# A change to a kernel

A Trainium2 kernel in Tile for eight cores. Each change is traced through the code before it is run; then its result is given, and at the end why.

## The inputs

From the reference program:

~~~python
D_MODEL = 1024
BATCH = 1
SEQ = 256
DEPTH = 1
GRID_W = 64
CTX_LEN = 256
HEAD_DIM = 64
A_HEADS = 8
A_KV_HEADS = 2
A_GROUP = A_HEADS // A_KV_HEADS
WINDOW = 128
BLOCK = 128
A_SCALE = HEAD_DIM ** -0.5
MLA_HEADS = 8
MLA_NOPE = 64
MLA_ROPE = 32
MLA_V = 64
MLA_Q_LORA = 384
MLA_KV_LORA = 256
MLA_SCALE = (MLA_NOPE + MLA_ROPE) ** -0.5
A_Q_W = A_HEADS * HEAD_DIM
A_KV_W = A_KV_HEADS * HEAD_DIM
PROJ_SPLITS = (A_Q_W, A_Q_W + A_KV_W, A_Q_W + 2 * A_KV_W, A_Q_W + 2 * A_KV_W + MLA_Q_LORA,
               A_Q_W + 2 * A_KV_W + MLA_Q_LORA + MLA_KV_LORA)
PROJ_WIDTH = A_Q_W + 2 * A_KV_W + MLA_Q_LORA + MLA_KV_LORA + MLA_ROPE
MIX_WIDTH = A_HEADS * HEAD_DIM + MLA_HEADS * MLA_V
N_EXPERTS = 32
TOP_K = 4
D_FF = 1024
SWIGLU_LIMIT = 7.0
SWIGLU_ALPHA = 1.702
MOE_BLOCK = 256
ROPE_BASE = 10000.0
EPS = 1e-6
NEG_INF = -1e30
kernel_name = 'hybrid_swa_mla_moe_dit_layer'
_drawn_inputs = setup_float32
def setup_float32(seed: int = 0) -> dict:
    key = jax.random.key(0)
    ks = jax.random.split(key, 24)
    f32 = jnp.float32
    L, D = DEPTH, D_MODEL
    def nrm(k, shape, scale):
        return jax.random.normal(k, shape, f32) * scale
    return {
        'x': nrm(ks[0], (BATCH, SEQ, D), 1.0),
        'c': nrm(ks[1], (BATCH, D), 1.0),
        'ctx': nrm(ks[2], (BATCH, CTX_LEN, D), 1.0),
        'c_ctx': nrm(ks[3], (D,), 1.0),
        'w_ada': nrm(ks[4], (L, D, 6 * D), 0.5 * D ** -0.5),
        'b_ada': nrm(ks[5], (L, 6 * D), 0.02),
        'g_mix_pre': 1.0 + nrm(ks[6], (L, D), 0.1),
        'g_mix_post': 1.0 + nrm(ks[7], (L, D), 0.1),
        'w_in': nrm(ks[8], (L, D, PROJ_WIDTH), D ** -0.5),
        'sink': nrm(ks[9], (L, A_HEADS), 1.0),
        'g_q_a': 1.0 + nrm(ks[10], (L, MLA_Q_LORA), 0.1),
        'w_uq': nrm(ks[11], (L, MLA_Q_LORA, MLA_HEADS * (MLA_NOPE + MLA_ROPE)), MLA_Q_LORA ** -0.5),
        'g_kv_a': 1.0 + nrm(ks[12], (L, MLA_KV_LORA), 0.1),
        'w_ukv': nrm(ks[13], (L, MLA_KV_LORA, MLA_HEADS * (MLA_NOPE + MLA_V)), MLA_KV_LORA ** -0.5),
        'w_o': nrm(ks[14], (L, MIX_WIDTH, D), MIX_WIDTH ** -0.5),
        'g_ffn_pre': 1.0 + nrm(ks[15], (L, D), 0.1),
        'g_ffn_post': 1.0 + nrm(ks[16], (L, D), 0.1),
        'w_router': nrm(ks[17], (L, D, N_EXPERTS), D ** -0.5),
        'b_router': nrm(ks[18], (L, N_EXPERTS), 0.01),
        'w_gate_up': nrm(ks[19], (L, N_EXPERTS, D, 2 * D_FF), D ** -0.5),
        'b_gate_up': nrm(ks[20], (L, N_EXPERTS, 2 * D_FF), 0.02),
        'w_down': nrm(ks[21], (L, N_EXPERTS, D_FF, D), D_FF ** -0.5),
        'b_down': nrm(ks[22], (L, N_EXPERTS, D), 0.02),
    }
def setup_float32(seed=0):
    import zlib
    import numpy as np
    out = dict(_drawn_inputs(seed))
    spreads = {}
    factors = {'sink': 8.0, 'b_gate_up': 8.0, 'b_down': 8.0, 'g_q_a': 3.477, 'b_router': 4.927}
    for name, (base, spread) in spreads.items():
        noise = np.random.default_rng([zlib.crc32(name.encode()), seed]).standard_normal(out[name].shape)
        drawn = base * np.exp(spread * noise) if base else spread * noise
        out[name] = jnp.asarray(drawn.astype(out[name].dtype))
    for name, factor in factors.items():
        out[name] = (out[name] * factor).astype(out[name].dtype)
    return out
def setup_inputs():
    return {k: jnp.asarray(v).astype(jnp.bfloat16) for k, v in setup_float32(0).items()}
~~~

## The kernel

This version passes the check below.

~~~python
import numpy as np
import ml_dtypes
import concourse.bass as bass
from concourse import mybir
ACTF = mybir.ActivationFunctionType
ALU = mybir.AluOpType
AX = mybir.AxisListType
BF = mybir.dt.bfloat16
F32 = mybir.dt.float32
EPS = 1e-6
A_SCALE = 64 ** -0.5
B_SCALE = 96 ** -0.5
GROUPS = [list(range(8))]
CAP = 64
SLOW = 96
RING = 16
def input_shard_spec():
    r8 = ("core_a", "core_b", "hbm")
    return {
        "x": (None, r8, None),
        "ctx": (None, r8, None),
        "w_ada": (None, None, r8),
        "b_ada": (None, r8),
        "sink": (None, r8),
        "w_uq": (None, None, r8),
        "w_ukv": (None, None, r8),
        "w_gate_up": (None, r8, None, None),
        "b_gate_up": (None, r8, None),
        "w_down": (None, r8, None, None),
        "b_down": (None, r8, None),
    }
def _rope_tables():
    def ang(rot):
        row = np.repeat(np.arange(4, dtype=np.float32), 64)
        col = np.tile(np.arange(64, dtype=np.float32), 4)
        q = rot // 4
        inv = (10000.0 ** (-np.arange(q, dtype=np.float32) / q)).astype(np.float32)
        a = np.concatenate([row[:, None] * inv, col[:, None] * inv], axis=-1)
        return np.cos(a).T, np.sin(a).T
    ca, sa = ang(64)
    cb, sb = ang(32)
    one = np.ones((64, 256), np.float32)
    tab_a = np.concatenate([ca, ca, -sa, sa], axis=0)
    tab_b = np.concatenate([one, cb, cb, -sb, sb], axis=0)
    return np.concatenate([tab_a, tab_b], axis=1).astype(np.float32)
def _consts():
    i = np.arange(128)
    pa = ((i[:, None] - i[None, :]) % 64 == 0) * 1.0
    pb = ((i[:, None] >= 64) & (i[None, :] >= 64) & ((i[:, None] - i[None, :]) % 32 == 0)) * 1.0
    up = (i[:, None] < i[None, :]) * 1.0
    m0 = np.where(i[None, :] <= i[:, None], 0.0, -1e30)
    m1 = np.where(i[None, :] >= i[:, None], 0.0, -1e30)
    return np.concatenate([pa, pb, m0, m1, up], axis=1).astype(ml_dtypes.bfloat16)
def _blocks():
    blk = np.zeros((8, 512))
    for r in range(8):
        blk[r, r * 64:(r + 1) * 64] = 1.0
    return blk.astype(ml_dtypes.bfloat16)
def kernel(tc, ins, outs):
    nc = tc.nc
    out = outs[0]
    PE, DVE, ACT, POOL, SP = nc.tensor, nc.vector, nc.scalar, nc.gpsimd, nc.sync
    def sync_dep(later, earlier, why):
        tc.add_manual_dep(later.ins, earlier.ins.name,
                          mybir.DependencyInfo(mybir.DependencyClass.Sync, mybir.DependencyReason.DATA), reason=why)
    def mm(o, l, r, start, stop):
        return PE.matmul(o, l, r, start=start, stop=stop, skip_group_check=True)
    tabs_d = nc.inline_tensor(_rope_tables(), name="rope_tabs")
    cst_d = nc.inline_tensor(_consts(), name="const_mats")
    blk_d = nc.inline_tensor(_blocks(), name="block_rows")
    cp = tc.sbuf_pool(name="const", bufs=1)
    pool = cp.__enter__()
    pp_cm = tc.psum_pool(name="ps", bufs=7)
    pp = pp_cm.__enter__()
    pw_cm = tc.psum_pool(name="psw", bufs=1)
    pw = pw_cm.__enter__()
    wp_cm = tc.sbuf_pool(name="wring", bufs=1)
    wp = wp_cm.__enter__()
    def bank(name):
        return pp.tile([128, 512], F32, name=name, tag="b")
    def bank16(name):
        return pp.tile([128, 1024], BF, name=name, tag="b")
    p0_cm = tc.sbuf_pool(name="ph0", bufs=1)
    p0 = p0_cm.__enter__()
    p1_cm = tc.sbuf_pool(name="ph1", bufs=1)
    p1 = p1_cm.__enter__()
    epst = pool.tile([128, 1], F32, name="epst")
    DVE.memset(epst[:], EPS)
    warm = pool.tile([128, 1], F32, name="warm")
    ACT.activation(warm[:], epst[:], ACTF.Sqrt)
    xt = pool.tile([64, 1024], BF, name="xt")
    wada = p1.tile([128, 8, 768], BF, name="wada")
    wada_src = ins["w_ada"][0].rearrange("(k p) f -> p k f", p=128)
    crow = p1.tile([16, 128], BF, name="crow")
    SP.dma_start(out=xt[0:32, :], in_=ins["x"][0])
    ACT.dma_start(out=xt[32:64, :], in_=ins["ctx"][0])
    SP.dma_start(out=crow[0:8, :], in_=ins["c"][0].rearrange("(k p) -> k p", p=128))
    ACT.dma_start(out=crow[8:16, :], in_=ins["c_ctx"][:].rearrange("(k p) -> k p", p=128))
    for g in range(4):
        SP.dma_start(out=wada[:, 2 * g:2 * g + 2, :], in_=wada_src[:, 2 * g:2 * g + 2, :])
    bada = p1.tile([1, 768], BF, name="bada")
    SP.dma_start(out=bada[:], in_=ins["b_ada"][:, :])
    grow = p1.tile([40, 128], BF, name="grow")
    ofs = 0
    gofs = {}
    for nme, n in (("g_mix_pre", 8), ("g_mix_post", 8), ("g_ffn_pre", 8), ("g_ffn_post", 8), ("g_q_a", 3), ("g_kv_a", 2)):
        gofs[nme] = ofs
        SP.dma_start(out=grow[ofs:ofs + n, :], in_=ins[nme][0].rearrange("(k p) -> k p", p=128))
        ofs += n
    NR = ofs
    pid_sp = SP.partition_id()
    pid_pe = PE.partition_id()
    pid_dve = DVE.partition_id()
    onest = pool.tile([128, 128], BF, name="ones")
    POOL.memset(onest[:], 1.0)
    ones = onest[:]
    idx = pool.tile([128, 128], F32, name="idx")
    POOL.iota(idx[:], [[1, 128]], base=0, channel_multiplier=-1, allow_small_or_imprecise_dtypes=True)
    identt = pool.tile([128, 128], BF, name="ident")
    DVE.tensor_scalar(identt[:], idx[:], 0.0, None, ALU.is_equal)
    ident = identt[:]
    iot = pool.tile([128, CAP], F32, name="iot")
    POOL.iota(iot[:], [[1, CAP]], base=-1000, channel_multiplier=0, allow_small_or_imprecise_dtypes=True)
    sinkf_t = pool.tile([128, 1], F32, name="sinkf")
    own = pool.tile([128, 32], F32, name="own")
    DVE.memset(own[:], 0.0)
    DVE.memset(own[:, bass.ds(pid_dve * 4, 4)], 1.0)
    def rsq(o, i_, scale):
        ACT.activation(o, i_, ACTF.Sqrt, bias=epst[0:o.shape[0], 0:1], scale=scale)
        DVE.reciprocal(o, o)
    busy = [pw.tile([128, 512], F32, name="busy", tag="w")]
    fill = pool.tile([128, 256], BF, name="fill")
    POOL.memset(fill[:], 0.0)
    def keep_busy(n, rhs=None):
        for _ in range(n):
            mm(busy[0][:, 0:256], fill[:, 0:128], fill[:] if rhs is None else rhs, True, True)
    ms_cm = tc.manual_schedule(engines={mybir.EngineType.PE, mybir.EngineType.Activation, mybir.EngineType.DVE, mybir.EngineType.Pool})
    ms_cm.__enter__()
    tk = p0.tile([128, 512], BF, name="tk")
    tv = p0.tile([128, 512], BF, name="tv")
    va = p0.tile([128, 4, 128], BF, name="va")
    vb = p0.tile([128, 4, 128], BF, name="vb")
    ss = pool.tile([64, 2], F32, name="ss")
    xn = p1.tile([64, 1024], BF, name="xn")
    ACT.activation(xn[:, 0:512], xt[:, 0:512], ACTF.Square, accum_out=ss[:, 0:1])
    DVE.scalar_tensor_tensor(xn[:, 512:1024], xt[:, 512:1024], 1.0, xt[:, 512:1024], ALU.mult, ALU.mult, accum_out=ss[:, 1:2])
    s1 = pool.tile([64, 1], F32, name="s1")
    DVE.tensor_tensor(s1[:], ss[:, 0:1], ss[:, 1:2], ALU.add)
    rx = pool.tile([64, 1], F32, name="rx")
    rsq(rx[:], s1[:], 1.0 / 1024)
    DVE.tensor_scalar(xn[:], xt[:], rx[:, 0:1], None, ALU.mult)
    keep_busy(15)
    xp0 = bank16("xp0")
    for k in range(8):
        PE.transpose(xp0[:, 64 * k:64 * (k + 1)], xn[:, 128 * k:128 * (k + 1)], ident[0:64, 0:64])
    xmsg = p1.tile([128, 512], BF, name="xmsg")
    DVE.tensor_copy(xmsg[:], xp0[:, 0:512])
    xall = p1.tile([128, 8, 512], BF, name="xall")
    trc = bank16("trc")
    PE.transpose(trc[:, 0:16], crow[:], ident[0:16, 0:16])
    ccol = pool.tile([128, 16], F32, name="ccol")
    DVE.tensor_copy(ccol[:], trc[:, 0:16])
    th = pool.tile([128, 16], F32, name="th")
    ACT.activation(th[:], ccol[:], ACTF.Tanh, scale=0.5)
    sc = pool.tile([128, 16], BF, name="sc")
    DVE.tensor_scalar(th[:], th[:], 0.5, 0.5, ALU.mult, ALU.add)
    DVE.tensor_tensor(sc[:], ccol[:], th[:], ALU.mult)
    mps = bank("mps")
    scv = sc[:].rearrange("p (a k) -> p k a", a=2)
    for k in range(8):
        for i in range(6):
            mm(mps[:, 2 * i:2 * i + 2], wada[:, k, 128 * i:128 * (i + 1)], scv[:, k, :], k == 0 and i == 0, False)
    for i in range(6):
        mm(mps[:, 2 * i:2 * i + 2], bada[0:1, 128 * i:128 * (i + 1)], ones[0:1, 0:2], False, True)
    mown = pool.tile([128, 12], F32, name="mown")
    mcopy = DVE.tensor_copy(mown[:], mps[:, 0:12])
    mall = pool.tile([128, 8, 12], F32, name="mall")
    with tc.collective(replica_groups=GROUPS, shared_outs=[xall[:], mall[:]], sems=2) as cc:
        inc = cc.remote_dma_broadcast_einops(xall[:], xmsg[:], remote_sem=cc.sems[0], repeat="R p f -> S p R f")
        inc2 = cc.remote_dma_broadcast_einops(mall[:], mown[:], remote_sem=cc.sems[1], repeat="R p f -> S p R f")
        cc.wait_inc(cc.sems[0], inc, acquire=[xall[:]])
        cc.wait_inc(cc.sems[1], inc2, acquire=[mall[:]])
    identf = pool.tile([32, 32], F32, name="identf")
    def staged(dst, src):
        sync_dep(SP.dma_start(out=dst, in_=src), mcopy, "after the modulation exchange")
    wi = ins["w_in"][0].rearrange("(k p) f -> p k f", p=128)
    wlat = p0.tile([128, 8, 128], BF, name="wlat")
    staged(wlat[:], wi[:, :, bass.ds(((pid_sp + 3) % 5) * 128 + 768, 128)])
    wk = p0.tile([128, 8, 128], BF, name="wk")
    staged(wk[:, :, 0:64], wi[:, :, bass.ds((pid_sp // 4) * 64 + 512, 64)])
    wq = p0.tile([128, 8, 128], BF, name="wq")
    staged(wq[:, :, 0:64], wi[:, :, bass.ds(pid_sp * 64, 64)])
    tabs = p0.tile([128, 512], F32, name="tabs")
    tab_a, tab_b = tabs[:, 0:256], tabs[:, 256:512]
    staged(tabs[:], tabs_d[:])
    cst = pool.tile([128, 640], BF, name="cst")
    staged(cst[:], cst_d[:])
    pa, pb, m0, m1, upm = [cst[:, 128 * i:128 * (i + 1)] for i in range(5)]
    wv = p0.tile([128, 8, 128], BF, name="wv")
    staged(wv[:, :, 0:64], wi[:, :, bass.ds((pid_sp // 4) * 64 + 640, 64)])
    staged(wv[:, :, 64:96], wi[:, :, 1408:1440])
    sink = pool.tile([128, 1], BF, name="sink")
    staged(sink[:], ins["sink"][0:1, 0:1].to_broadcast([128, 1]))
    wukv = p0.tile([128, 2, 128], BF, name="wukv")
    staged(wukv[:], ins["w_ukv"][0].rearrange("(k p) f -> p k f", p=128))
    wuq = p0.tile([128, 3, 128], BF, name="wuq")
    staged(wuq[:, :, 0:96], ins["w_uq"][0].rearrange("(k p) f -> p k f", p=128))
    trg = bank16("trg")
    PE.transpose(trg[:, 0:NR], grow[0:NR, :], ident[0:NR, 0:NR])
    cols = pool.tile([128, 40], F32, name="cols")
    DVE.tensor_copy(cols[:, 0:NR], trg[:, 0:NR])
    keep_busy(24)
    mv = mall[:].rearrange("p r (i a) -> p (r i) a", a=2)
    a1 = pool.tile([128, 8, 2], F32, name="a1")
    gm = cols[:, gofs["g_mix_pre"]:gofs["g_mix_pre"] + 8]
    b1 = pool.tile([128, 8, 2], F32, name="b1")
    DVE.scalar_tensor_tensor(a1[:], mv[:, 8:16, :], 1.0, gm.unsqueeze(2).to_broadcast([128, 8, 2]), ALU.add, ALU.mult)
    b1op = DVE.tensor_copy(b1[:], mv[:, 0:8, :])
    hT = p0.tile([128, 8, 512], BF, name="hT")
    xv = xall[:].rearrange("p R (k a t) -> p k a R t", k=8, a=2)
    for k in range(8):
        for h in range(2):
            o = hT[:, k, 256 * h:256 * (h + 1)].rearrange("p (R t) -> p R t", R=8)
            i_ = xv[:, k, h]
            if h == 1 and k in (3, 6):
                POOL.tensor_scalar(o, i_, a1[:, k, h:h + 1], b1[:, k, h:h + 1], ALU.mult, ALU.add)
            elif h == 1 and k != 5:
                ACT.activation(o, i_, ACTF.Identity, bias=b1[:, k, h:h + 1], scale=a1[:, k, h:h + 1])
            else:
                DVE.tensor_scalar(o, i_, a1[:, k, h:h + 1], b1[:, k, h:h + 1], ALU.mult, ALU.add)
    p1_cm.__exit__(None, None, None)
    p2_cm = tc.sbuf_pool(name="ph2", bufs=1, reuse_waits="tile")
    p2 = p2_cm.__enter__()
    chunks = {}
    ring = []
    gate = []
    stream = []
    order = [(e, j) for e in range(4) for j in range(6)]
    nload = [0]
    def paced(dst, src, after):
        d = SP.dma_start(out=dst, in_=src)
        if after is not None:
            gate[:] = [after] * 3
        if gate:
            sync_dep(d, gate.pop(), "behind an exchange")
        if len(stream) >= 3:
            sync_dep(d, stream[-3], "weight stream pacing")
        stream.append(d)
    def load_chunk(e, j, after):
        n_ = 6 * e + j
        if n_ < RING:
            ring.append(wp.tile([128, 4096], BF, name=f"w{n_}"))
        w = ring[n_ % RING]
        if j < 4:
            dst = w[:].rearrange("p (k g f) -> p k g f", k=8, g=2)
            src = ins["w_gate_up"][0, e].rearrange("(k p) (g c f) -> c p k g f", p=128, g=2, c=4)[j]
            for g in range(2):
                paced(dst[:, :, g, :], src[:, :, g, :], after if g == 0 else None)
        else:
            dst = w[:].rearrange("p (k f) -> p k f", k=4)
            src = ins["w_down"][0, e, 512 * (j - 4):512 * (j - 3), :].rearrange("(k p) f -> p k f", p=128)
            n = 1 if (e, j) == (3, 5) else 2
            for g in range(0, 4, n):
                paced(dst[:, g:g + n, :], src[:, g:g + n, :], after if g == 0 else None)
        chunks[(e, j)] = dst
    def more(n, after=None):
        for _ in range(n):
            if nload[0] < 24:
                load_chunk(*order[nload[0]], after)
                nload[0] += 1
                after = None
    def small(dst, src):
        d = SP.dma_start(out=dst, in_=src)
        sync_dep(d, stream[-2], "behind the first weights")
    lps = bank("lps")
    for k in range(8):
        mm(lps[:, 0:256], wlat[:, k, :], hT[:, k, bass.ds((pid_pe // 5) * 256, 256)], k == 0, k == 7)
    lown = p2.tile([128, 256], BF, name="lown")
    lcopy = ACT.copy(lown[:], lps[:, 0:256])
    for w in (wk, wq):
        POOL.tensor_copy(w[:, :, 64:96], w[:, :, 32:64])
        POOL.tensor_copy(w[:, :, 96:128], w[:, :, 0:32])
    POOL.memset(tk[64:128, 256:512], 0.0)
    POOL.memset(tv[96:128, 256:512], 0.0)
    POOL.tensor_copy(sinkf_t[:], sink[:])
    lat = p2.tile([128, 8, 256], BF, name="lat")
    gq = cols[:, gofs["g_q_a"]:gofs["g_q_a"] + 3]
    gkv = cols[:, gofs["g_kv_a"]:gofs["g_kv_a"] + 2]
    wuqs = p2.tile([128, 3, 128], BF, name="wuqs")
    wukvs = p2.tile([128, 2, 128], BF, name="wukvs")
    with tc.collective(replica_groups=GROUPS, shared_outs=[lat[:]], sems=1) as cc:
        inc = cc.remote_dma_broadcast_einops(lat[:], lown[:], remote_sem=cc.sems[0], repeat="R p f -> S p R f")
        POOL.tensor_copy(wv[:, :, 96:112], wv[:, :, 80:96])
        POOL.tensor_copy(wv[:, :, 112:128], wv[:, :, 64:80])
        for i in range(2):
            POOL.tensor_scalar(wukvs[:, i, :], wukv[:, i, :], gkv[:, i:i + 1], None, ALU.mult)
        POOL.tensor_copy(wuq[:, :, 96:112], wuq[:, :, 80:96])
        POOL.tensor_copy(wuq[:, :, 112:128], wuq[:, :, 64:80])
        for i in range(3):
            POOL.tensor_scalar(wuqs[:, i, :], wuq[:, i, :], gq[:, i:i + 1], None, ALU.mult)
        cc.wait_inc(cc.sems[0], inc, acquire=[lat[:]])
    sq = p2.tile([128, 8, 256], BF, name="sq")
    POOL.tensor_tensor(sq[:, 2:5, :], lat[:, 2:5, :], lat[:, 2:5, :], ALU.mult)
    POOL.memset(va[:, :, 64:128], 0.0)
    POOL.memset(vb[:, :, 0:64], 0.0)
    POOL.tensor_copy(identf[:], ident[0:32, 0:32])
    kps = bank("kps")
    for k in range(8):
        mm(kps[:], wk[:, k, :], hT[:, k, :], k == 0, k == 7)
    tkop = DVE.tensor_tensor(tk[:, 0:256], kps[:, 0:256], tab_a, ALU.mult)
    more(1, tkop)
    more(1)
    wo = p0.tile([128, 1024], BF, name="wo")
    small(wo[0:64, :], ins["w_o"][0, bass.ds(pid_sp * 64, 64), :])
    small(wo[64:128, :], ins["w_o"][0, bass.ds(pid_sp * 64 + 512, 64), :])
    more(1)
    wr = pool.tile([128, 8, 32], BF, name="wr")
    small(wr[:], ins["w_router"][0].rearrange("(k p) f -> p k f", p=128))
    brow = pool.tile([1, 32], BF, name="brow")
    small(brow[:], ins["b_router"][:, :])
    more(1)
    bgu = pool.tile([8, 4, 2, 128], BF, name="bgu")
    bdn = pool.tile([4, 1024], BF, name="bdn")
    blk = pool.tile([8, 512], BF, name="blk")
    for e in range(4):
        for g in range(2):
            small(bgu[4 * g:4 * g + 4, e], ins["b_gate_up"][0, e, 1024 * g:1024 * (g + 1)].rearrange("(j f p) -> f j p", j=2, f=4))
    more(1)
    small(bdn[:], ins["b_down"][0])
    small(blk[:], blk_d[:])
    more(1)
    ACT.copy(tk[0:64, 256:512], kps[0:64, 256:512])
    qps = bank("qps")
    for k in range(8):
        mm(qps[:, 0:256], wq[:, k, :], hT[:, k, 0:256], k == 0, k == 7)
    tq = p2.tile([128, 256], BF, name="tq")
    DVE.tensor_tensor(tq[:], qps[:, 0:256], tab_a, ALU.mult)
    kdps = bank("kdps")
    mm(kdps[:], pa, tk[:], True, True)
    kd = p2.tile([128, 512], BF, name="kd")
    ACT.copy(kd[:, 0:256], kdps[:, 0:256])
    DVE.tensor_copy(kd[:, 256:512], kdps[:, 256:512])
    vps = bank("vps")
    for k in range(2):
        mm(vps[:], wv[:, k, :], hT[:, k, :], k == 0, False)
    def scores(name, q, kmat, use_sink):
        ps = []
        for j in range(2):
            t = bank(f"s{name}{j}")
            mm(t[:], q[:, 128 * j:128 * (j + 1)], kmat[:], True, not use_sink)
            if use_sink:
                if j == 0:
                    mm(t[:, 128:256], ident, m0, False, True)
                else:
                    mm(t[:, 0:128], ident, m1, False, True)
            ps.append(t)
        return ps
    sA = scores("a", tq, kd, True)
    for k in range(2, 8):
        mm(vps[:], wv[:, k, :], hT[:, k, :], False, k == 7)
    DVE.tensor_tensor(sq[:, 0:2, :], lat[:, 0:2, :], lat[:, 0:2, :], ALU.mult)
    DVE.tensor_tensor(sq[:, 5:7, :], lat[:, 5:7, :], lat[:, 5:7, :], ALU.mult)
    def small_tiles(name):
        return [[p2.tile([128, 1], F32, name=f"{n}{name}{j}") for j in range(2)] for n in ("mx", "nm", "sm", "es")]
    mxA, nmA, smA, esA = small_tiles("a")
    PA = [p2.tile([128, 512], BF, name=f"Pa{j}") for j in range(2)]
    sinkf = sinkf_t
    for j in range(2):
        DVE.tensor_reduce(mxA[j][:], sA[j][:], AX.X, ALU.max)
        DVE.tensor_scalar(nmA[j][:], mxA[j][:], A_SCALE, sinkf[:, 0:1], ALU.mult, ALU.max)
        DVE.tensor_scalar(nmA[j][:], nmA[j][:], -1.0, None, ALU.mult)
        ACT.activation(PA[j][:], sA[j][:], ACTF.Exp, bias=nmA[j][:, 0:1], scale=A_SCALE, accum_out=smA[j][:])
        ACT.activation(esA[j][:], sinkf[:], ACTF.Exp, bias=nmA[j][:, 0:1], scale=1.0)
    ssc = bank("ssc")
    for t in range(4):
        s0 = 0 if t < 2 else 5
        for i in range(2):
            mm(ssc[:, t:t + 1], sq[:, s0 + i, 128 * (t % 2):128 * (t % 2 + 1)], ones[:, 0:1], i == 0, i == 1)
    for j in range(2):
        for i in range(3):
            mm(ssc[:, 4 + j:5 + j], sq[:, 2 + i, 128 * j:128 * (j + 1)], ones[:, 0:1], i == 0, i == 2)
    kvps = bank("kvps")
    for t in range(4):
        s0 = 0 if t < 2 else 5
        for i in range(2):
            mm(kvps[:, 128 * t:128 * (t + 1)], lat[:, s0 + i, 128 * (t % 2):128 * (t % 2 + 1)], wukvs[:, i, :], i == 0, i == 1)
    rin = p2.tile([128, 6], F32, name="rin")
    rv = p2.tile([128, 6], F32, name="rv")
    nt = p2.tile([128, 6], F32, name="nt")
    I32 = mybir.dt.int32
    DVE.tensor_scalar(rin[:, 0:4], ssc[:, 0:4], 1.0 / 256, EPS, ALU.mult, ALU.add)
    DVE.tensor_scalar(rin[:, 4:6], ssc[:, 4:6], 1.0 / 384, EPS, ALU.mult, ALU.add)
    DVE.tensor_tensor(tv[:, 0:256], vps[:, 0:256], tab_b, ALU.mult)
    ACT.copy(tv[0:96, 256:512], vps[0:96, 256:512])
    DVE.tensor_scalar(rv[:].bitcast(I32), rin[:].bitcast(I32), -0.5, 1595932665.0, ALU.mult, ALU.add)
    DVE.tensor_tensor(smA[0][:], smA[0][:], esA[0][:], ALU.add)
    DVE.tensor_tensor(nt[:], rv[:], rv[:], ALU.mult)
    DVE.reciprocal(smA[0][:], smA[0][:])
    DVE.scalar_tensor_tensor(nt[:], nt[:], -0.703952253, rin[:], ALU.mult, ALU.mult)
    DVE.tensor_scalar(PA[0][:], PA[0][:], smA[0][:, 0:1], None, ALU.mult)
    DVE.scalar_tensor_tensor(rv[:], nt[:], 1.68191391, rv[:], ALU.add, ALU.mult)
    DVE.tensor_tensor(smA[1][:], smA[1][:], esA[1][:], ALU.add)
    DVE.tensor_tensor(nt[:], rv[:], rv[:], ALU.mult)
    DVE.reciprocal(smA[1][:], smA[1][:])
    DVE.scalar_tensor_tensor(nt[:], nt[:], -0.5, rin[:], ALU.mult, ALU.mult)
    DVE.tensor_scalar(PA[1][:], PA[1][:], smA[1][:, 0:1], None, ALU.mult)
    DVE.scalar_tensor_tensor(rv[:], nt[:], 1.5, rv[:], ALU.add, ALU.mult)
    qbps = bank("qbps")
    for i in range(3):
        mm(qbps[:, 0:256], wuqs[:, i, :], lat[:, 2 + i, :], i == 0, i == 2)
    krps = bank("krps")
    mm(krps[:], pb, tv[:], True, True)
    vtp = bank16("vtp")
    for t in range(4):
        PE.transpose(vtp[:, 64 * t:64 * (t + 1)], tv[0:64, 128 * t:128 * (t + 1)], ident[0:64, 0:64])
    kT = p2.tile([128, 512], BF, name="kT")
    ACT.copy(kT[64:128, :], krps[64:128, :])
    kvv = kvps[:].rearrange("p (t f) -> p t f", t=4)
    rvb = rv[:, 0:4].unsqueeze(2).to_broadcast([128, 4, 64])
    knt = p2.tile([128, 4, 64], BF, name="knt")
    DVE.tensor_tensor(knt[:], kvv[:, :, 0:64], rvb, ALU.mult)
    qb = p2.tile([128, 256], BF, name="qb")
    DVE.tensor_tensor(qb[:], qbps[:, 0:256], tab_b, ALU.mult)
    PTA = p2.tile([128, 4, 256], BF, name="PTa")
    tpA = [bank16(f"tpa{j}") for j in range(2)]
    for t in range(4):
        PE.transpose(tpA[0][:, 128 * t:128 * (t + 1)], PA[0][:, 128 * t:128 * (t + 1)], ident)
    ktp = bank16("ktp")
    for t in range(4):
        PE.transpose(ktp[0:64, 128 * t:128 * (t + 1)], knt[:, t, :], ident)
    ACT.copy(kT[0:64, 0:256], ktp[0:64, 0:256])
    DVE.tensor_copy(kT[0:64, 256:512], ktp[0:64, 256:512])
    for t in range(4):
        PE.transpose(tpA[1][:, 128 * t:128 * (t + 1)], PA[1][:, 128 * t:128 * (t + 1)], ident)
    rq = p2.tile([128, 2], F32, name="rq")
    DVE.tensor_scalar(rq[:], rv[:, 4:6], B_SCALE, None, ALU.mult)
    DVE.tensor_copy(va[:, :, 0:64], vtp[:, 0:256].rearrange("p (t f) -> p t f", t=4))
    ACT.copy(PTA[:, :, 0:128], tpA[0][:, 0:512].rearrange("p (t q) -> p t q", t=4))
    sB = scores("b", qb, kT, False)
    mxB, nmB, smB, _ = small_tiles("b")
    PB = [p2.tile([128, 512], BF, name=f"Pb{j}") for j in range(2)]
    for j in range(2):
        DVE.tensor_reduce(mxB[j][:], sB[j][:], AX.X, ALU.max)
        DVE.tensor_scalar(nmB[j][:], mxB[j][:], rq[:, j:j + 1], -1.0, ALU.mult, ALU.mult)
        if j == 0:
            ACT.copy(PTA[:, :, 128:256], tpA[1][:, 0:512].rearrange("p (t q) -> p t q", t=4))
        ACT.activation(PB[j][:], sB[j][:], ACTF.Exp, bias=nmB[j][:, 0:1], scale=rq[:, j:j + 1], accum_out=smB[j][:])
    mixps = bank("mixps")
    for t in range(4):
        mm(mixps[:, 0:256], va[:, t, :], PTA[:, t, :], t == 0, False)
    DVE.tensor_tensor(vb[:, :, 64:128], kvv[:, :, 64:128], rvb, ALU.mult)
    PTB = p2.tile([128, 4, 256], BF, name="PTb")
    tpB = [bank16(f"tpb{j}") for j in range(2)]
    keep_busy(10)
    for j in range(2):
        DVE.reciprocal(smB[j][:], smB[j][:])
        DVE.tensor_scalar(PB[j][:], PB[j][:], smB[j][:, 0:1], None, ALU.mult)
        for t in range(4):
            PE.transpose(tpB[j][:, 128 * t:128 * (t + 1)], PB[j][:, 128 * t:128 * (t + 1)], ident)
    ACT.copy(PTB[:, :, 0:128], tpB[0][:, 0:512].rearrange("p (t q) -> p t q", t=4))
    DVE.tensor_copy(PTB[:, :, 128:256], tpB[1][:, 0:512].rearrange("p (t q) -> p t q", t=4))
    keep_busy(2)
    mixo = p2.tile([128, 256], BF, name="mixo")
    for j in range(2):
        for t in range(4):
            mm(mixps[:, 128 * j:128 * (j + 1)], vb[:, t, :], PTB[:, t, 128 * j:128 * (j + 1)], False, t == 3)
    DVE.tensor_copy(mixo[:], mixps[:, 0:256])
    ACT.activation(warm[:], PTB[:, 0, 0:1], ACTF.Sqrt)
    def partials(srcs, name, pl):
        o = pl.tile([128, 8, 8, 32], BF, name=name)
        for i in range(4):
            ov = o[:, :, 2 * i:2 * i + 2, :].rearrange("p s c t -> p c s t")
            sv = srcs[i][:].rearrange("p (c s t) -> p c s t", c=2, s=8)
            if i % 2 == 0:
                done = ACT.copy(ov, sv)
            else:
                DVE.tensor_copy(ov, sv)
        return o, done
    def reduce_tokens(msg, name, pl, n):
        got = pl.tile([128, 8, 256], BF, name=name)
        with tc.collective(replica_groups=GROUPS, shared_outs=[got[:]], sems=1) as cc:
            inc = cc.remote_dma_broadcast_einops(got[:], msg[:].rearrange("p s c t -> p s (c t)"), remote_sem=cc.sems[0],
                                                 rearrange="R p S f -> S p R f")
            cc.wait_inc(cc.sems[0], inc, acquire=[got[:]])
        keep_busy(n, msg[:, 0:4, 0:2, :].rearrange("p s c t -> p s (c t)"))
        tot = bank(f"{name}s")
        for r in range(8):
            mm(tot[:, 0:256], ident, got[:, r, :], r == 0, r == 7)
        return tot[:, 0:256].rearrange("p (c t) -> p c t", c=8)
    keep_busy(2)
    ypp = [bank(f"ypp{i}") for i in range(4)]
    for c in range(8):
        mm(ypp[c // 2][:, 256 * (c % 2):256 * (c % 2 + 1)], wo[:, 128 * c:128 * (c + 1)], mixo[:], c % 2 == 0, True)
    xop = bank16("xop")
    for c in range(8):
        PE.transpose(xop[:, 32 * c:32 * (c + 1)], xt[0:32, 128 * c:128 * (c + 1)], ident[0:32, 0:32])
    ymsg, ydone = partials(ypp, "ymsg", p2)
    more(1, ydone)
    more(2)
    xT = pool.tile([128, 8, 32], F32, name="xT")
    ACT.copy(xT[:], xop[:, 0:256].rearrange("p (c t) -> p c t", c=8))
    gp = cols[:, gofs["g_mix_post"]:gofs["g_mix_post"] + 8]
    gf = cols[:, gofs["g_ffn_pre"]:gofs["g_ffn_pre"] + 8]
    gfp = cols[:, gofs["g_ffn_post"]:gofs["g_ffn_post"] + 8]
    gm2 = pool.tile([128, 8], F32, name="gm2")
    DVE.tensor_tensor(gm2[:], mv[:, 16:24, 0], gp, ALU.mult)
    sh3 = pool.tile([128, 8], F32, name="sh3")
    DVE.tensor_copy(sh3[:], mv[:, 24:32, 0])
    a4 = pool.tile([128, 8], F32, name="a4")
    DVE.scalar_tensor_tensor(a4[:], mv[:, 32:40, 0], 1.0, gf, ALU.add, ALU.mult)
    gm5 = pool.tile([128, 8], F32, name="gm5")
    DVE.tensor_tensor(gm5[:], mv[:, 40:48, 0], gfp, ALU.mult)
    y3 = reduce_tokens(ymsg, "yin", p2, 24)
    def sumsq(src3, name):
        s2 = pool.tile([128, 8, 32], BF, name=f"s2{name}")
        ACT.activation(s2[:], src3, ACTF.Square)
        sp_ = bank(f"sp{name}")
        for c in range(8):
            mm(sp_[:, 0:32], ones, s2[:, c, :], c == 0, c == 7)
        return sp_
    def rms_row(sp_, name):
        r = pool.tile([128, 32], F32, name=f"r{name}")
        rsq(r[:], sp_[:, 0:32], 1.0 / 1024)
        return r[:].unsqueeze(1).to_broadcast([128, 8, 32])
    def bc8(col):
        return col.unsqueeze(2).to_broadcast([128, 8, 32])
    spy = sumsq(y3, "y")
    keep_busy(8)
    t1 = pool.tile([128, 8, 32], F32, name="t1")
    DVE.tensor_tensor(t1[:], y3, bc8(gm2[:]), ALU.mult)
    r_y = rms_row(spy, "y")
    p2_cm.__exit__(None, None, None)
    p0_cm.__exit__(None, None, None)
    p3_cm = tc.sbuf_pool(name="ph3", bufs=1, reuse_waits="tile")
    p3 = p3_cm.__enter__()
    DVE.tensor_tensor(t1[:], t1[:], r_y, ALU.mult)
    x2 = pool.tile([128, 8, 32], F32, name="x2")
    DVE.tensor_tensor(x2[:], t1[:], xT[:], ALU.add)
    spx = sumsq(x2[:], "x")
    keep_busy(8)
    t2 = p3.tile([128, 8, 32], F32, name="t2")
    DVE.tensor_tensor(t2[:], x2[:], bc8(a4[:]), ALU.mult)
    r_x = rms_row(spx, "x")
    ACT.activation(warm[:], warm[:], ACTF.Exp)
    DVE.tensor_tensor(t2[:], t2[:], r_x, ALU.mult)
    h2f = p3.tile([128, 8, 32], F32, name="h2f")
    hmsg = pool.tile([128, 256], BF, name="hmsg")
    hhi = hmsg[:].rearrange("p (t c) -> p c t", c=8)
    hlo = p3.tile([128, 8, 32], BF, name="hlo")
    DVE.tensor_tensor(hhi, t2[:], bc8(sh3[:]), ALU.add)
    DVE.tensor_tensor(h2f[:], t2[:], bc8(sh3[:]), ALU.add)
    DVE.tensor_tensor(hlo[:], h2f[:], hhi, ALU.subtract)
    lgps = bank("lgps")
    mm(lgps[0:32, 0:32], brow[0:1, :], ones[0:1, 0:32], True, False)
    for c in range(8):
        mm(lgps[0:32, 0:32], wr[:, c, :], hhi[:, c, :], False, False)
    for c in range(8):
        mm(lgps[0:32, 0:32], wr[:, c, :], hlo[:, c, :], False, c == 7)
    lgo = pool.tile([32, 32], F32, name="lgo")
    lgcopy = DVE.tensor_copy(lgo[:], lgps[0:32, 0:32])
    more(1, lgcopy)
    more(RING - nload[0])
    hall = p3.tile([128, 8, 256], BF, name="hall")
    lgT = p3.tile([32, 8, 32], F32, name="lgT")
    with tc.collective(replica_groups=GROUPS, shared_outs=[hall[:], lgT[:]], sems=2) as cc:
        inc = cc.remote_dma_broadcast_einops(hall[:], hmsg[:], remote_sem=cc.sems[0], repeat="R p f -> S p R f")
        inc2 = cc.remote_dma_broadcast_einops(lgT[:], lgo[:], remote_sem=cc.sems[1], repeat="R p f -> S p R f")
        cc.wait_inc(cc.sems[0], inc, acquire=[hall[:]])
        cc.wait_inc(cc.sems[1], inc2, acquire=[lgT[:]])
    twos = pool.tile([4, 512], BF, name="twos")
    POOL.tensor_scalar(twos[:], blk[0:4, :], 2.0, None, ALU.mult)
    keep_busy(9)
    htok = p3.tile([128, 2, 1024], BF, name="htok")
    hallv = hall[:].rearrange("p r (t c) -> p (r t) c", c=8)
    hp = [bank16(f"hp{j}") for j in range(2)]
    tc.mark_branch_hint_location("crowded", "LikelyTaken", [mybir.EngineType.PE, mybir.EngineType.DVE, mybir.EngineType.Activation])
    lps2 = bank("lps2")
    for j in range(2):
        PE.transpose(lps2[:, 32 * j:32 * (j + 1)], lgT[:, 4 * j:4 * (j + 1), :].rearrange("p a b -> p (a b)"), identf[:])
    for c in range(8):
        PE.transpose(hp[0][:, 128 * c:128 * (c + 1)], hallv[:, 0:128, c], ident)
    L = pool.tile([128, 2, 32], F32, name="L")
    DVE.tensor_copy(L[:], lps2[:, 0:64].rearrange("p (j e) -> p j e", j=2))
    ACT.copy(htok[:, 0, :], hp[0][:])
    m8 = pool.tile([128, 2, 8], F32, name="m8")
    nmx = pool.tile([128, 2], F32, name="nmx")
    E = p3.tile([128, 2, 32], F32, name="E")
    Em = p3.tile([128, 2, 32], F32, name="Em")
    es_ = pool.tile([128, 2], F32, name="es_")
    k4 = pool.tile([128, 2, 4], BF, name="k4")
    k32 = pool.tile([128, 2, 32], BF, name="k32")
    for j in range(2):
        DVE.max(m8[:, j, :], L[:, j, :])
    for j in range(2):
        DVE.scalar_tensor_tensor(k32[:, j, :], L[:, j, :], m8[:, j, 3:4], own[:], ALU.is_ge, ALU.mult)
    with nc.allow_low_precision("sum of zeros and ones"):
        DVE.tensor_reduce(k4[:], k32[:].rearrange("p j (r e) -> p j e r", e=4), AX.X, ALU.add)
    rps = bank("rps")
    mm(rps[:, 0:4], upm, k4[:, 0, :], True, True)
    mm(rps[:, 4:8], upm, k4[:, 1, :], True, False)
    mm(rps[:, 4:8], ones, k4[:, 0, :], False, True)
    cps = bank("cps")
    for j in range(2):
        mm(cps[0:1, 0:4], ones[:, 0:1], k4[:, j, :], j == 0, j == 1)
    for c in range(8):
        PE.transpose(hp[1][:, 128 * c:128 * (c + 1)], hallv[:, 128:256, c], ident)
    pos = pool.tile([128, 8], F32, name="pos")
    DVE.scalar_tensor_tensor(pos[:], k4[:].rearrange("p j e -> p (j e)"), -1000.0, rps[:, 0:8], ALU.mult, ALU.add)
    cmf = pool.tile([1, 1], F32, name="cmf")
    DVE.tensor_reduce(cmf[:], cps[0:1, 0:4], AX.X, ALU.max)
    cmax = pool.tile([1, 1], mybir.dt.int32, name="cmax")
    DVE.tensor_copy(cmax[:], cmf[:])
    w4 = pool.tile([128, 2, 4], F32, name="w4")
    sel = p3.tile([128, 2, 4, CAP], BF, name="sel")
    for j in range(2):
        DVE.tensor_tensor(sel[:, j], iot[:].unsqueeze(1).to_broadcast([128, 4, CAP]),
                          pos[:, 4 * j:4 * j + 4].unsqueeze(2).to_broadcast([128, 4, CAP]), ALU.is_equal)
    ACT.copy(htok[:, 1, 0:512], hp[1][:, 0:512])
    DVE.tensor_copy(htok[:, 1, 512:1024], hp[1][:, 512:1024])
    fps = [bank(f"fps{i}") for i in range(4)]
    for i in range(4):
        for h in range(2):
            mm(fps[i][:, 256 * h:256 * (h + 1)], fill[:, 0:128], fill[:], h == 0, False)
    ms_cm.__exit__(None, None, None)
    largest = nc.values_load(cmax[:], min_val=0, max_val=256)
    def gates():
        DVE.tensor_scalar(nmx[:], m8[:, :, 0], -1.0, None, ALU.mult)
        for j in range(2):
            ACT.activation(E[:, j, :], L[:, j, :], ACTF.Exp, bias=nmx[:, j:j + 1], scale=1.0)
            DVE.scalar_tensor_tensor(Em[:, j, :], L[:, j, :], m8[:, j, 3:4], E[:, j, :], ALU.is_ge, ALU.mult, accum_out=es_[:, j:j + 1])
        DVE.reciprocal(es_[:], es_[:])
        for j in range(2):
            DVE.tensor_scalar(w4[:, j, :], Em[:, j, bass.ds(pid_dve * 4, 4)], es_[:, j:j + 1], 0.5, ALU.mult, ALU.mult)
    def select(p_, e0, n, pl, sfx):
        sel_ = pl.tile([128, 2, n, CAP], BF, name=f"sel{sfx}")
        pv = pos[:].rearrange("p (j e) -> p j e", j=2)[:, :, e0:e0 + n]
        for j in range(2):
            DVE.scalar_tensor_tensor(sel_[:, j], iot[:].unsqueeze(1).to_broadcast([128, n, CAP]), float(CAP * p_),
                                     pv[:, j].unsqueeze(2).to_broadcast([128, n, CAP]), ALU.add, ALU.is_equal)
        return sel_
    def dispatch(sel_, n, pl, sfx):
        X_ = pl.tile([128, 8, n * CAP], BF, name=f"X{sfx}")
        w_ = n * CAP
        per = 512 // w_
        for b in range(8 // per):
            xp = bank(f"xp{sfx}{b}")
            for i in range(per):
                c = per * b + i
                for j in range(2):
                    mm(xp[:, w_ * i:w_ * (i + 1)], htok[:, j, 128 * c:128 * (c + 1)],
                       sel_[:, j].rearrange("p e s -> p (e s)"), j == 0, j == 1)
            o = X_[:, per * b:per * (b + 1), :].rearrange("p c s -> p (c s)")
            if b % 2:
                ACT.copy(o, xp[:])
            else:
                DVE.tensor_copy(o, xp[:])
        return X_
    def gate_table(sel_, e0, n, pl, sfx):
        selw = pl.tile([128, 2, n, 2, CAP], BF, name=f"selw{sfx}")
        WT_ = pl.tile([128, n, 256], BF, name=f"WT{sfx}")
        for d_ in range(2):
            for j in range(2):
                DVE.tensor_tensor(selw[:, j, :, d_, :], sel_[:, j],
                                  w4[:, j, e0:e0 + n].unsqueeze(2).to_broadcast([128, n, CAP]), ALU.mult)
        for j in range(2):
            wtp = bank16(f"wtp{sfx}{j}")
            for e in range(n):
                PE.transpose(wtp[:, 128 * e:128 * (e + 1)], selw[:, j, e].rearrange("p d s -> p (d s)"), ident)
            DVE.tensor_copy(WT_[:, :, 128 * j:128 * (j + 1)], wtp[:, 0:128 * n].rearrange("p (e t) -> p e t", e=n))
        return WT_
    def gate_up(e, h, Xe, ac, pl, sfx):
        gp_ = bank(f"gu{sfx}_{h}")
        mm(gp_[:], bgu[:, e, h, :], blk[:], True, False)
        for j in (2 * h, 2 * h + 1):
            w = chunks[(e, j)]
            for k in range(8):
                for g in range(2):
                    for f in range(2):
                        q_ = 4 * g + 2 * (j % 2) + f
                        mm(gp_[:, 64 * q_:64 * (q_ + 1)], w[:, k, g, 128 * f:128 * (f + 1)], Xe[:, k, :], False, k == 7)
        nb = 2
        g1 = pl.tile([128, 256], BF, name=f"g1_{sfx}_{h}", tag="g1", bufs=nb)
        DVE.tensor_scalar(g1[:], gp_[:, 0:256], 7.0, None, ALU.min)
        tg = pl.tile([128, 256], BF, name=f"tg_{sfx}_{h}", tag="tg", bufs=nb)
        ACT.activation(tg[:], g1[:], ACTF.Tanh, scale=0.851)
        l1 = pl.tile([128, 256], BF, name=f"l1_{sfx}_{h}", tag="l1", bufs=nb)
        DVE.tensor_scalar(l1[:], gp_[:, 256:512], 7.0, -7.0, ALU.min, ALU.max)
        aa = pl.tile([128, 256], BF, name=f"aa_{sfx}_{h}", tag="aa", bufs=nb)
        DVE.scalar_tensor_tensor(aa[:], tg[:], 1.0, g1[:], ALU.add, ALU.mult)
        DVE.scalar_tensor_tensor(ac[:, 4 * h:4 * h + 4, :].rearrange("p f s -> p (f s)"), l1[:], 1.0, aa[:], ALU.add, ALU.mult)
        return tg
    def down(e, ac, sfx, hook=None):
        yp = bank(f"yp{sfx}")
        for h in range(2):
            mm(yp[64 * h:64 * (h + 1), :], twos[:, CAP * e:CAP * (e + 1)], bdn[:, 512 * h:512 * (h + 1)], True, False)
        for f in range(8):
            w = chunks[(e, 4 + f // 4)]
            for h in range(2):
                mm(yp[64 * h:64 * (h + 1), :], ac[:, f, :], w[:, f % 4, 512 * h:512 * (h + 1)], False, f == 7)
        return yp
    def combine(yp, WTe, pl, sfx, first, last):
        nb = 2
        ys = pl.tile([128, 512], BF, name=f"ys_{sfx}", tag="ys", bufs=nb)
        ACT.copy(ys[:, 0:256], yp[:, 0:256])
        DVE.tensor_copy(ys[:, 256:512], yp[:, 256:512])
        for c in range(8):
            h = c // 4
            mm(fps[c // 2][:, 256 * (c % 2):256 * (c % 2 + 1)], ys[64 * h:64 * (h + 1), 128 * (c % 4):128 * (c % 4 + 1)],
               WTe[64 * h:64 * (h + 1), :], False, last)
    def preload_sqrt(t):
        ACT.activation(warm[:], t[:, 0:1], ACTF.Sqrt, bias=epst[:, 0:1], scale=0.0)
    def refill(n, state):
        for _ in range(n):
            if state[0] < 24:
                load_chunk(*order[state[0]], None)
                state[0] += 1
    def relaxed():
        del stream[:]
    def fast(pl):
        state = [RING]
        X = dispatch(sel, 4, pl, "m")
        gates()
        for e in range(4):
            ac = pl.tile([128, 8, CAP], BF, name=f"ac_{e}", tag="ac", bufs=2)
            for h in range(2):
                tg = gate_up(e, h, X[:, :, CAP * e:CAP * (e + 1)], ac, pl, f"m{e}")
                refill(2, state)
            if e == 0:
                WT = gate_table(sel, 0, 4, pl, "m")
            if e == 3:
                preload_sqrt(tg)
            yp = down(e, ac, f"m{e}")
            refill(2, state)
            combine(yp, WT[:, e, :], pl, f"m{e}", e == 0, e == 3)
    def slow(pl):
        state = [RING]
        blk2 = pl.tile([4, 4 * SLOW], BF, name="blk2")
        POOL.memset(blk2[:], 0.0)
        one4 = identf[0:4, 0:4]
        for r in range(4):
            POOL.tensor_copy(blk2[:, SLOW * r:SLOW * (r + 1)], one4[:, r:r + 1].to_broadcast([4, SLOW]))
        twos2 = pl.tile([4, 4 * SLOW], BF, name="twos2")
        POOL.tensor_scalar(twos2[:], blk2[:], 2.0, None, ALU.mult)
        bg = pl.tile([4, 4, 4, 128], BF, name="bg")
        for e in range(4):
            for g in range(2):
                SP.dma_start(out=bg[2 * g:2 * g + 2, e],
                             in_=ins["b_gate_up"][0, e, 1024 * g:1024 * (g + 1)].rearrange("(j f p) -> f j p", j=4, f=2))
        iot2 = pl.tile([128, SLOW], F32, name="iot2")
        POOL.iota(iot2[:], [[1, SLOW]], base=-1000, channel_multiplier=0, allow_small_or_imprecise_dtypes=True)
        def spread(p_, sfx):
            sel = pl.tile([128, 2, 4, SLOW], BF, name=f"sel{sfx}", tag="sel")
            for j in range(2):
                DVE.scalar_tensor_tensor(sel[:, j], iot2[:].unsqueeze(1).to_broadcast([128, 4, SLOW]), float(SLOW * p_),
                                         pos[:, 4 * j:4 * j + 4].unsqueeze(2).to_broadcast([128, 4, SLOW]), ALU.add, ALU.is_equal)
            X = pl.tile([128, 8, 4 * SLOW], BF, name=f"X{sfx}", tag="X")
            for c in range(8):
                xp = bank(f"xp{sfx}{c}")
                for j in range(2):
                    mm(xp[:, 0:4 * SLOW], htok[:, j, 128 * c:128 * (c + 1)], sel[:, j].rearrange("p e s -> p (e s)"), j == 0, j == 1)
                if c % 2:
                    ACT.copy(X[:, c, :], xp[:, 0:4 * SLOW])
                else:
                    DVE.tensor_copy(X[:, c, :], xp[:, 0:4 * SLOW])
            return sel, X
        def table(sel, sfx):
            WT = pl.tile([SLOW, 4, 256], BF, name=f"WT{sfx}", tag="WT")
            selw = pl.tile([128, 2, 4, SLOW], BF, name=f"selw{sfx}", tag="selw")
            for j in range(2):
                DVE.tensor_tensor(selw[:, j], sel[:, j], w4[:, j].unsqueeze(2).to_broadcast([128, 4, SLOW]), ALU.mult)
                wtp = bank16(f"wtp{sfx}{j}")
                for e in range(4):
                    PE.transpose(wtp[0:SLOW, 128 * e:128 * (e + 1)], selw[:, j, e], ident)
                DVE.tensor_copy(WT[:, :, 128 * j:128 * (j + 1)], wtp[0:SLOW, 0:512].rearrange("p (e t) -> p e t", e=4))
            return WT
        def one(e, X, WTe, sfx, weights, after_load, first):
            ac = pl.tile([128, 8, SLOW], BF, name=f"ac{sfx}", tag="ac", bufs=2)
            n = 2 * SLOW
            for j in range(4):
                w = weights(e, j)
                gp_ = bank(f"gu{sfx}_{j}")
                mm(gp_[:, 0:4 * SLOW], bg[:, e, j, :], blk2[:], True, False)
                for k in range(8):
                    for q_ in range(4):
                        mm(gp_[:, SLOW * q_:SLOW * (q_ + 1)], w[:, k, q_ // 2, 128 * (q_ % 2):128 * (q_ % 2 + 1)],
                           X[:, k, SLOW * e:SLOW * (e + 1)], False, k == 7)
                g1 = pl.tile([128, n], BF, name=f"g1{sfx}_{j}", tag="g1", bufs=2)
                DVE.tensor_scalar(g1[:], gp_[:, 0:n], 7.0, None, ALU.min)
                tg = pl.tile([128, n], BF, name=f"tg{sfx}_{j}", tag="tg", bufs=2)
                ACT.activation(tg[:], g1[:], ACTF.Tanh, scale=0.851)
                l1 = pl.tile([128, n], BF, name=f"l1{sfx}_{j}", tag="l1", bufs=2)
                DVE.tensor_scalar(l1[:], gp_[:, n:2 * n], 7.0, -7.0, ALU.min, ALU.max)
                aa = pl.tile([128, n], BF, name=f"aa{sfx}_{j}", tag="aa", bufs=2)
                DVE.scalar_tensor_tensor(aa[:], tg[:], 1.0, g1[:], ALU.add, ALU.mult)
                DVE.scalar_tensor_tensor(ac[:, 2 * j:2 * j + 2, :].rearrange("p f s -> p (f s)"), l1[:], 1.0, aa[:], ALU.add, ALU.mult)
                after_load()
            yp = [bank(f"yp{sfx}_0"), pw.tile([128, 512], F32, name=f"yp{sfx}_1", tag="w")]
            for h in range(2):
                mm(yp[h][0:SLOW, :], twos2[:, SLOW * e:SLOW * (e + 1)], bdn[:, 512 * h:512 * (h + 1)], True, False)
            for j in range(2):
                w = weights(e, 4 + j)
                for f in range(4):
                    for h in range(2):
                        mm(yp[h][0:SLOW, :], ac[:, 4 * j + f, :], w[:, f, 512 * h:512 * (h + 1)], False, j == 1 and f == 3)
                after_load()
            ys = pl.tile([SLOW, 1024], BF, name=f"ys{sfx}", tag="ys", bufs=2)
            ACT.copy(ys[:, 0:512], yp[0][0:SLOW, :])
            DVE.tensor_copy(ys[:, 512:1024], yp[1][0:SLOW, :])
            for c in range(8):
                mm(fps[c // 2][:, 256 * (c % 2):256 * (c % 2 + 1)], ys[:, 128 * c:128 * (c + 1)], WTe, False, e == 3)
            return tg
        sel, X = spread(0, "s")
        gates()
        WT = table(sel, "s")
        for e in range(4):
            tg = one(e, X, WT[:, e, :], f"s{e}", lambda e_, j: chunks[(e_, j)], lambda: refill(1, state), e == 0)
        with tc.If(largest > SLOW):
            for p_ in range(1, -(-256 // SLOW)):
                sel, X = spread(p_, f"r{p_}")
                WT = table(sel, f"r{p_}")
                def reload(e, j):
                    load_chunk(e, j, None)
                    return chunks[(e, j)]
                for e in range(4):
                    tg = one(e, X, WT[:, e, :], f"r{p_}{e}", reload, lambda: None, False)
        preload_sqrt(epst)
    with tc.If(largest > CAP, preferred_fallthrough_block=True, label="crowded") as cmp:
        relaxed()
        with tc.sbuf_pool(name="slow", bufs=1) as pl:
            slow(pl)
    with cmp.Else():
        relaxed()
        with tc.sbuf_pool(name="fast", bufs=1) as pl:
            fast(pl)
    mt_cm = tc.manual_schedule(engines={mybir.EngineType.PE, mybir.EngineType.Activation, mybir.EngineType.DVE})
    mt_cm.__enter__()
    busy[0] = pw.tile([128, 512], F32, name="busy2", tag="w")
    fo, _ = partials(fps, "fo", p3)
    f3 = reduce_tokens(fo, "fin", p3, 11)
    spf = sumsq(f3, "f")
    keep_busy(6, fo[:, 1, :, :].rearrange("p c t -> p (c t)"))
    t3 = pool.tile([128, 8, 32], F32, name="t3")
    DVE.tensor_tensor(t3[:], f3, bc8(gm5[:]), ALU.mult)
    r_f = rms_row(spf, "f")
    DVE.tensor_tensor(t3[:], t3[:], r_f, ALU.mult)
    p3_cm.__exit__(None, None, None)
    p4_cm = tc.sbuf_pool(name="ph4", bufs=1, reuse_waits="tile")
    p4 = p4_cm.__enter__()
    oT = pool.tile([128, 8, 32], BF, name="oT")
    DVE.tensor_tensor(oT[:], t3[:], x2[:], ALU.add)
    op = bank16("op")
    for c in range(8):
        PE.transpose(op[0:32, 128 * c:128 * (c + 1)], oT[:, c, :], ident)
    om = p4.tile([32, 1024], BF, name="om")
    DVE.tensor_copy(om[:, 0:512], op[0:32, 0:512])
    ACT.copy(om[:, 512:1024], op[0:32, 512:1024])
    mt_cm.__exit__(None, None, None)
    oall = p4.tile([32, 8, 1024], BF, name="oall")
    with tc.collective(replica_groups=GROUPS, shared_outs=[oall[:]], sems=1) as cc:
        inc = cc.remote_dma_broadcast_einops(oall[:], om[:], remote_sem=cc.sems[0], repeat="R p f -> S p R f")
        cc.wait_inc(cc.sems[0], inc, acquire=[oall[:]])
    SP.dma_start(out=out[0].rearrange("(r p) d -> p r d", p=32), in_=oall[:])
    for cm in (p4_cm, wp_cm, pw_cm, pp_cm, cp):
        cm.__exit__(None, None, None)
~~~

## The check

Each version is built for the chip and then run in the instruction-level simulator with its race detector on. The run must end, and the outputs must be finite and agree with the reference within bounds. A version can fail by a data race, a semaphore race, a deadlock, NaN or inf, wrong values, a read of memory that it has not written, or a refusal by the build. The simulator fills memory that was never written with NaN and refuses most reads of bytes that still belong to an earlier tile. Tile gives a tile its slot at its first write; tiles of one tag take their slots in the order in which the code first writes them, while other ready work may be reordered; a deadlock over slots is found when the kernel is built. The race detector takes semaphore waits and drains, with what follows from them, as order. Queue order serves between TensorE's matmuls and transposes, except in the row-tile case below; on another engine it does not order a compute instruction's write after an earlier compute instruction's read, whatever the distance. It also counts as data races, when nothing orders them, two engines on one PSUM bank and 32-partition quadrant, reads included; two matmuls from different row tiles of one tiling mode into one bank and quadrant; and two Pool instructions in which different Q7 cores both read or both write the same 16 partitions, the cores being counted from each operand's start partition. A wait on an engine's compute instruction covers its earlier compute instructions. Most reads of SBUF or PSUM bytes last written under another tensor's name are refused, padding included.

## Change 1, to the kernel above

~~~diff
--- before.py
+++ after.py
@@ -240,7 +240,7 @@
     def paced(dst, src, after):
         d = SP.dma_start(out=dst, in_=src)
         if after is not None:
-            gate[:] = [after] * 3
+            gate[:] = [after] * (2 if after is b1op else 3)
         if gate:
             sync_dep(d, gate.pop(), "behind an exchange")
         if len(stream) >= 3:
@@ -308,8 +308,8 @@
     for k in range(8):
         mm(kps[:], wk[:, k, :], hT[:, k, :], k == 0, k == 7)
     tkop = DVE.tensor_tensor(tk[:, 0:256], kps[:, 0:256], tab_a, ALU.mult)
+    more(1, b1op)
     more(1, tkop)
-    more(1)
     wo = p0.tile([128, 1024], BF, name="wo")
     small(wo[0:64, :], ins["w_o"][0, bass.ds(pid_sp * 64, 64), :])
     small(wo[64:128, :], ins["w_o"][0, bass.ds(pid_sp * 64 + 512, 64), :])
@@ -689,12 +689,14 @@
         DVE.scalar_tensor_tensor(aa[:], tg[:], 1.0, g1[:], ALU.add, ALU.mult)
         DVE.scalar_tensor_tensor(ac[:, 4 * h:4 * h + 4, :].rearrange("p f s -> p (f s)"), l1[:], 1.0, aa[:], ALU.add, ALU.mult)
         return tg
-    def down(e, ac, sfx, hook=None):
+    def down(e, ac, sfx):
         yp = bank(f"yp{sfx}")
         for h in range(2):
             mm(yp[64 * h:64 * (h + 1), :], twos[:, CAP * e:CAP * (e + 1)], bdn[:, 512 * h:512 * (h + 1)], True, False)
         for f in range(8):
             w = chunks[(e, 4 + f // 4)]
+            if e == 3 and f >= 4:
+                keep_busy(2, ac[:, 0:4, :].rearrange("p f s -> p (f s)"))
             for h in range(2):
                 mm(yp[64 * h:64 * (h + 1), :], ac[:, f, :], w[:, f % 4, 512 * h:512 * (h + 1)], False, f == 7)
         return yp
@@ -727,11 +729,17 @@
                 refill(2, state)
             if e == 0:
                 WT = gate_table(sel, 0, 4, pl, "m")
-            if e == 3:
-                preload_sqrt(tg)
-            yp = down(e, ac, f"m{e}")
-            refill(2, state)
-            combine(yp, WT[:, e, :], pl, f"m{e}", e == 0, e == 3)
+            if e < 3:
+                yp = down(e, ac, f"m{e}")
+                refill(2, state)
+                combine(yp, WT[:, e, :], pl, f"m{e}", e == 0, False)
+                continue
+            preload_sqrt(tg)
+            busy[0] = pw.tile([128, 512], F32, name="busy3", tag="w")
+            with tc.manual_schedule(engines={mybir.EngineType.PE}):
+                yp = down(e, ac, f"m{e}")
+                keep_busy(4, ac[:, 4:8, :].rearrange("p f s -> p (f s)"))
+                combine(yp, WT[:, e, :], pl, f"m{e}", False, True)
     def slow(pl):
         state = [RING]
         blk2 = pl.tile([4, 4 * SLOW], BF, name="blk2")
~~~

### Trace

1. The hunks in order.
 - `paced`: the gate list has two entries when `after is b1op`, else three. It touches DMA dependencies of the weight stream only.
 - After `tkop`: `more(1, b1op)` then `more(1, tkop)` replace `more(1, tkop)` then `more(1)`. Ring tiles `w0`, `w1`.
 - `down`: the unused `hook` parameter goes; for `e == 3 and f >= 4`, `keep_busy(2, ac[:, 0:4, :])` is added, writing `busy[0]` (pool `psw`, tag `w`, one slot).
 - `fast`: expert 3 is split off, with a new tile `busy3` of tag `w`, a PE-only manual schedule, four more filler matmuls over `ac[:, 4:8, :]`, and no last `refill`.

2. Is the gate consumed as meant? Chunk (0,0) has j = 0, so two DMAs.
 - The first gets `after=b1op`: gate = [b1op, b1op], pop leaves one. The second has `after=None` and pops the other. `stream` has length 2, with no pacing so far.
 - Chunk (0,1): gate = [tkop]*3; both DMAs pop, leaving one. Its second DMA sees `len(stream)` = 3 and paces on `stream[-3]`, the first DMA.
 - Chunk (0,2), from the later `more(1)`, pops the last tkop on its first DMA, and its second is paced alone.
 - `small` reads `stream[-2]` with four entries present. Calls to `more` still load chunks 0 to 5 in this region, so chunk numbering, ring slots and the counts for `more(RING - nload[0])` are unchanged.

3. Can the earlier load of `w0` hit live memory, or wait in a circle?
 - `b1op = DVE.tensor_copy(b1[:], mv[:, 0:8, :])` is assigned before `paced` is first called, so the name is bound.
 - The ring tiles come from pool `wring`, opened before `ph0` and `ph1`; the reuse of ph1's space by ph2 does not involve it. `w0` has had no earlier user.
 - `b1op` waits for `mall`, whose exchange does not need these loads. `tkop` needs `kps`, `tabs`, `wk` and `hT`; `wk` and `tabs` are staged loads written earlier in the code, waiting on `mcopy` only. DVE before `tkop` does not read `lat`. No dependency leads from `b1op` or `tkop` back to a chunk DMA.
 - The load may now run during the latent exchange. It writes `w0` only, which that exchange neither reads nor writes. It is a plain copy, not a crossbar transpose, so the hang that the Trainium skill "Debugging Trainium Hangs" gives for transposes beside remote writes does not arise.

4. Do the filler matmuls have legal operands with written bytes?
 - `ac` is [128, 8, 64]; `ac[:, 0:4, :]` flattens to [128, 256], matching `busy[0][:, 0:256]` and `fill[:]`. The stationary operand is `fill[:, 0:128]`, K = 128, M = 128, bf16, and the output is 1 KiB per partition of one bank.
 - For h = 0 the last `scalar_tensor_tensor` of `gate_up` writes `ac[:, 0:4]`; for h = 1 it writes `ac[:, 4:8]`. Both calls precede `down` for e = 3, and the new reads are under the same tile name. Tile adds the wait on DVE.
 - Inside `down`, f = 4 to 7 gives eight fillers reading the first half, then four reading the second half after it. Nothing unwritten is read, and nothing reads `busy3` itself.

5. Can a filler with `start=True` spoil the open accumulation in `yp`?
 - The Trainium skill "PSUM — Partial Sum Buffer" says that such a matmul clears the written bits of its own 2 KiB bank over the quadrants it writes. `busy3` fills a bank of pool `psw`; `yp` and the four `fps` are tiles of pool `ps`. Separate live tiles hold separate banks, so the bits of `yp` stay set.
 - Row tiles: fillers and the `yp` matmuls use all 128 rows. The 64-row `combine` matmuls put h = 0 in `fps[0]`, `fps[1]` and h = 1 in `fps[2]`, `fps[3]`. No bank receives different row tiles in that loop, as each c // 2 belongs to one h.

6. Can `busy3` get its one slot? Tag `w` in code order: `busy`, the `yp..._1` tiles of `slow`, `busy3`, `busy2`.
 - `busy` is last written by `keep_busy(9)` before the branch; no `keep_busy` call follows until the branch ends, except the new ones. The slow arm already takes the same slot inside the If, so it is free there.
 - The Else arm is the alternative path; `busy3` is written by PE only, and its last write is the fourth filler of `keep_busy(4, ...)`. `busy2` is first written after the branch. None of these waits for a later one.
 - Fillers before the new tile would have used the stale `busy`, but the assignment stands before `down` for e = 3, and e < 3 never reaches the new condition. `slow` does not call `down`.

7. Does program order on PE inside the new manual block close a cycle?
 - The order is bias matmuls, f = 0 to 3, then for each f = 4 to 7 two fillers and two `yp` matmuls, four fillers, and eight `combine` matmuls.
 - `combine` waits for `ys`, written by ACT and DVE from `yp`; both need finished `yp` matmuls, which come earlier on PE. Every gate, transpose and `gate_up` matmul that feeds `ac` or `WT` is written before the block.
 - Bank tag `b`: four of seven slots are `fps`, three rotate. `yp` of expert 3 is the last `b` tile in the arm; it needs an earlier gate or `yp` tile released, whose readers do not depend on it.
 - ACT and DVE remain free to be ordered by readiness. `preload_sqrt(tg)` keeps its dependency on the last `tg` and on `warm`.
 - Whether the builder takes a manual schedule inside a conditional is not printed; no line shows a refusal.

8. Does removing the last `refill` lose a load? `state` starts at 16; e = 0 makes three calls of two, reaching 22, and e = 1, h = 0 reaches 24. The calls in e = 3 were already empty. Chunk 23 is (3,5), loaded by then. In `combine` the flag `first` is unused and `last=True` still applies for e = 3, so the values are the same.

9. Weighing. The stream change alters timing and the gates of the first weight DMAs, with every dependency pointing backward. The fillers write only an otherwise idle bank. The riskiest new access is the `busy3` write between matmuls of the open `yp` group; `pw.tile([128, 512], F32, name="busy3", tag="w")` puts it in a bank apart from `yp` and `fps`. The leftover doubt is the nested manual schedule. The forecast is a pass.

Verdict before the run: it passes the check (chance of passing: 87 in 100).

### Result

The version passed the check.

## Why change 1 passed

A near version deadlocked:

~~~text
concourse.bass_interp.DeadlockException: Deadlock detected!
Tile yps0_1_1198 (needed by I-1200, InstMatmult from kernel.py::67) is waiting for a slot of tag 'w' of pool 'psw' (bufs=1); all of that tag's slots are held by busy_154.
Tile acs2_1442 (needed by I-1485, InstTensorScalarPtr from kernel.py::802) is waiting for a slot of tag 'ac' of pool 'slow' (bufs=2); all of that tag's slots are held by acs0_1016, acs1_1232.
Tile l1s2_2_1567 (needed by I-1568, InstTensorScalarPtr from kernel.py::799) is waiting for a slot of tag 'l1' of pool 'slow' (bufs=2); all of that tag's slots are held by l1s2_0_1481, l1s2_1_1524.
[cut]
~~~

From that version to this one:

~~~diff
--- before.py
+++ after.py
@@ -736,4 +736,5 @@
                 continue
             preload_sqrt(tg)
+            busy[0] = pw.tile([128, 512], F32, name="busy3", tag="w")
             with tc.manual_schedule(engines={mybir.EngineType.PE}):
                 yp = down(e, ac, f"m{e}")
~~~

The place most likely to break was tag `w` of `psw`, which has one slot (`bufs=1`). Code order there is `busy`, the `yp..._1` tiles of `slow`, `busy3`, `busy2`.

The near version lacks only `busy[0] = pw.tile([128, 512], F32, name="busy3", tag="w")`. Its fillers in expert 3 of `fast` therefore wrote the old `busy`. In Tile a tile's release depends on all its accessors. `busy` could then be released only after matmuls in the Else arm, while `slow`, written earlier under `tc.If`, needs the slot for `yps0_1`. The message names this directly: `yps0_1_1198` waits for tag 'w', held by `busy_154`. The lines on `acs2` and `l1s2_2` are likely consequences, as they wait behind work of expert 0 in `slow`.

With the new line the fillers write `busy3`, whose first write follows the `yp..._1` tiles. The last access to `busy` is then `keep_busy(9)`, before the branch, so every wait for the slot points backward in the code. `busy2` likewise follows the last filler. The deadlock arose at build, so no program reached a chip.

The trace in hindsight. Step 6 decided it: it ordered the tag `w` tiles and noted that fillers before the new tile "would have used the stale `busy`", the very fault of the near version, though it did not follow it to the slow arm's deadlock.

Step 5 is false in one phrase: "fillers and the `yp` matmuls use all 128 rows". The two bias matmuls into `yp` contract over 4 rows, since `twos` is [4, 512]. The f matmuls do use 128. This change does not touch those bias lines.

Step 7's open doubt, a manual schedule inside a conditional, is settled by the pass: the builder accepts it here. The other counts recompute correctly: eight plus four fillers, and `state` at 24 after expert 1's first `refill`.

To carry over. When writes to a one-slot tile are added inside a later conditional arm, check whether an earlier arm needs a new tile of that tag: the late writes postpone the old tile's release past that need.
